# A change to a kernel

A Trainium2 kernel in Tile. Each change is traced through the code before it is run; then its result is given, and at the end why.

## The inputs

From the reference program:

~~~python
D_MODEL = 2048
BATCH = 1
SEQ = 512
DEPTH = 2
EPS = 1e-6
GRID_W = 64
HEAD_DIM = 128
ATTN_HEADS = D_MODEL // 256
KV_HEADS = max(1, ATTN_HEADS // 4)
ATTN_WIDTH = ATTN_HEADS * HEAD_DIM
KV_WIDTH = KV_HEADS * HEAD_DIM
Q_BLOCK = 128
ROPE_THETA = 10000.0
ROPE_HALF = HEAD_DIM // 2
LRU_WIDTH = D_MODEL // 2
LRU_BLOCKS = 8
LRU_BLOCK = LRU_WIDTH // LRU_BLOCKS
LRU_C = 8.0
CONV_W = 4
CONV_PAD = (2, 1)
EVEN_IN = ATTN_WIDTH + 2 * KV_WIDTH + ATTN_WIDTH + 2 * LRU_WIDTH
EVEN_MIX = ATTN_WIDTH + LRU_WIDTH
MLSTM_HEADS = 8
MLSTM_V_DIM = D_MODEL // MLSTM_HEADS
MLSTM_QK_DIM = MLSTM_V_DIM // 2
MLSTM_WIDTH = MLSTM_HEADS * MLSTM_V_DIM
MLSTM_QK_WIDTH = MLSTM_HEADS * MLSTM_QK_DIM
MLSTM_CHUNK = 128
N_GATE_SETS = 4
ODD_IN = 2 * MLSTM_QK_WIDTH + 3 * MLSTM_WIDTH + N_GATE_SETS * MLSTM_HEADS
N_EVEN = (DEPTH + 1) // 2
N_ODD = DEPTH // 2
kernel_name = 'hybrid_gqa_rglru_mlstm_encoder'
~~~

The reference program's inputs, by name, type and shape:

~~~text
x: float32 [1, 512, 2048]
norm_gain: float32 [2, 2048]
final_gain: float32 [2048]
even_w_in: float32 [1, 2048, 4608]
even_w_out: float32 [1, 2048, 2048]
q_norm_gain: float32 [1, 128]
k_norm_gain: float32 [1, 128]
conv_w: float32 [1, 4, 1024]
conv_b: float32 [1, 1024]
lru_wa: float32 [1, 2, 8, 128, 128]
lru_ba: float32 [1, 2, 1024]
lru_wx: float32 [1, 2, 8, 128, 128]
lru_bx: float32 [1, 2, 1024]
lru_lambda: float32 [1, 2, 1024]
odd_w_in: float32 [1, 2048, 8224]
odd_gate_bias: float32 [1, 4, 8]
odd_norm_gain: float32 [1, 2048]
odd_w_out: float32 [1, 2048, 2048]
~~~

## The kernel

This version passes the check below. Parts that the changes do not touch are left out, as marked.

~~~python
from collections import deque
from contextlib import ExitStack
import numpy as np
import concourse.bacc as bacc
import concourse.bass as bass
import concourse.tile as tile
from concourse import mybir
from concourse.bass_utils import run_bass_kernel_spmd
F32 = mybir.dt.float32
F32R = mybir.dt.float32r
I32 = mybir.dt.int32
AF = mybir.ActivationFunctionType
ALU = mybir.AluOpType
AX = mybir.AxisListType
P = 128
S = 512
D = 2048
NT = S // P
KT = D // P
NCH = KT // 2
EPS = 1e-6
# ... lines 22 to 27 stand in the diff
PB_GF = 136
PB_COLS = 152
class Builder:
    def __init__(self, ctx, tc, a):
        self.tc, self.nc, self.a = tc, tc.nc, a
# ... lines 33 to 35 left out
        self.wp = ent(tc.tile_pool(name="wts", bufs=3))
        self.wq = ent(tc.tile_pool(name="wops", bufs=4))
        self.sp = ent(tc.tile_pool(name="slots", bufs=NSLOT))
        self.hp = ent(tc.tile_pool(name="halves", bufs=8))
        self.mp = ent(tc.tile_pool(name="small", bufs=4))
        self.bank = ent(tc.tile_pool(name="bulk", bufs=4, space=mem.PSUM))
        self.aux = ent(tc.tile_pool(name="aux", bufs=4, space=mem.PSUM))
        self.dp = ent(tc.tile_pool(name="dram", bufs=1, space=mem.DRAM))
        self.lanes = [deque(), deque()]
        self.later = deque()
        self.ts = None
        self.held = False
        self.uid = 0
    def name(self, s):
        self.uid += 1
        return f"{s}{self.uid}"
    def slot(self, s, dt=F32):
        return self.sp.tile([P, SLOT], dt, tag="slot", name=self.name(s))
    def slot2(self, s, dt=F32):
        return self.slot(s, dt)[:, 0:1024].rearrange("p (a b) -> p a b", a=2)
    def half(self, s, dt=F32):
        return self.hp.tile([P, 512], dt, tag="half", name=self.name(s))
    def psum(self, s, dt=F32):
        return self.aux.tile([P, 512], dt, tag="aux", name=self.name(s))
    def small(self, n, s, bufs=4):
# ... lines 61 to 63 left out
    def add(self, lane, gen):
        self.lanes[lane].append(gen)
    def pump(self, lane, n=1):
        q = self.lanes[lane]
        while n > 0 and q:
# ... lines 69 to 73 left out
    def drain_until(self, lane, cond):
        while not cond():
            assert self.lanes[lane], "nothing left to wait for"
            self.pump(lane)
# ... lines 78 to 104 left out
    def log1p_exp_neg_abs(self, x, n):
# ... lines 106 to 109 left out
        nc.scalar.activation(e, ab, AF.Exp, scale=-1.0)
# ... lines 111 to 120 left out
    def split(self, h, l, x):
        self.nc.scalar.copy(h, x)
        self.nc.vector.tensor_sub(l, x, h.bitcast(F32))
# ... lines 124 to 127 left out
    def tr_split(self, oh, ol, xh, xl, view=None):
        for src, dst, eng in ((xh, oh, self.nc.scalar.copy), (xl, ol, self.nc.vector.tensor_copy)):
# ... lines 130 to 135 left out
    def mm3(self, out, ah, al, bh, bl, start=True, stop=True):
        self.mm(out, ah, bh, start=start, stop=False)
        self.mm(out, ah, bl, start=False, stop=False)
        self.mm(out, al, bh, start=False, stop=stop)
    def load_consts(self):
# ... lines 141 to 147 left out
        ps = self.psum("warm")
        for _ in range(12):
            self.mm(ps[:, 0:P], self.ones, self.ones, start=True, stop=True)
        self.rcol = self.const([P, NT], "rcol")
        self.rB = self.const([P, S], "rB")
        self.r2 = self.const([P, NT], "r2")
# ... lines 154 to 170 left out
    def emit_load(self, i):
        if i >= len(self.steps) or i in self.raw:
            return
        g, c = self.steps[i]
        if g.get("ld"):
            g["ld"](c)
        raw = self.wp.tile([P, 2, 512], F32, tag="raw", name=self.name("raw"))
        if g["lay"] in ("W7", "last"):
            r4 = raw.rearrange("p a (j f) -> p (a j) f", j=2)
            k = 2 * g["order"][c]
            self.nc.sync.dma_start(out=r4, in_=g["w"][k * P:(k + 4) * P, :].rearrange("(j p) f -> p j f", p=P))
            if g["lay"] == "last":
                self.raw[i], self.raw[i + 1] = r4, None
                return
            s = self.w7_sums(r4)
            for j in range(2):
                self.raw[i + j] = r4[:, 2 * j:2 * j + 2, :], s[:, j]
            return
        if i == 0:
            for j in range(2):
                self.nc.sync.dma_start(out=self.xraw[0][:, j, :], in_=self.a["xT"][j * P:(j + 1) * P, :])
# ... lines 192 to 198 stand in the diff
        g, c = self.steps[i]
        if i == 0:
            self.first_split(g)
            return
        if g.get("pre"):
            g["pre"](c)
# ... lines 205 to 210 stand in the diff
        wh = self.wq.tile([P, 2, 512], F32R, tag="wh", name=self.name("wh"))
        wl = self.wq.tile([P, 2, 512], F32R, tag="wl", name=self.name("wl"))
        if g["lay"] == "last":
            wh, wl = (t.rearrange("p a (j f) -> p (a j) f", j=2) for t in (wh, wl))
        self.split(wh, wl, raw)
        self.wsp[i] = (wh, wl)
    def first_split(self, g):
        raw = self.raw.pop(0)
        wh = self.wq.tile([P, 2, 512], F32R, tag="wh", name=self.name("wh"))
        wl = self.wq.tile([P, 2, 512], F32R, tag="wl", name=self.name("wl"))
        for part in g["first"]():
            self.split(wh[:, part, :], wl[:, part, :], raw[:, part, :])
        self.wsp[0] = (wh, wl)
    def bulk_mm(self, g, ps, xs, ws, b, c):
        (xh, xl), (wh, wl) = xs, ws
        f = slice(b * P, (b + 1) * P)
        for j in range(2):
            st = c == 0 and j == 0
            sp = c == NCH - 1 and j == 1
            if g["lay"] == "T":
                self.mm3(ps.rearrange("p (t s) -> p t s", t=2), wh[:, j, f], wl[:, j, f], xh[:, j], xl[:, j], st, sp)
            else:
                t, h = b // 2, slice(b % 2 * P, b % 2 * P + P)
                self.mm3(ps, xh[:, j, t, h], xl[:, j, t, h], wh[:, j, :], wl[:, j, :], st, sp)
    def ahead(self, i, loads, splits):
# ... lines 236 to 242 stand in the diff
        self.steps = [(g, c) for g in groups for c in range(NCH)]
        self.raw, self.wsp = {}, {}
        self.nload = self.nsplit = 0
        self.ahead(0, 2, 1)
        i = 0
# ... lines 248 to 253 stand in the diff
            while self.later:
                self.evac_later()
            if g["lay"] == "last":
                self.run_last(g, i)
                i += NCH
                continue
            for c in range(NCH):
                self.ahead(i, 3, 2)
                g["c"] = c
                ws = self.wsp.pop(i)
                for b in range(4):
# ... lines 265 to 271 stand in the diff
                        g["evac"](b, g["ps"][b])
                    if g.get("after"):
                        g["after"]()
                    self.pump(0)
                self.pump(1)
# ... lines 277 to 286 stand in the diff
            po.tensor_tensor(out=s[:, :, q, :], in0=x, in1=y, op=op)
        return s
    def w7_ops(self, raw, s):
        wh = self.wq.tile([P, 8, P], F32R, tag="wh", name=self.name("wh"))
        wl = self.wq.tile([P, 8, P], F32R, tag="wl", name=self.name("wl"))
# ... lines 292 to 297 stand in the diff
        ts = self.slot("ts")[:, 0:1024].rearrange("p (q s) -> p q s", q=4)
        po.tensor_tensor(out=ts[:, 0, :], in0=x[:, 1, 0, :], in1=x[:, 0, 0, :], op=ALU.subtract)
        po.tensor_tensor(out=ts[:, 2, :], in0=x[:, 1, 1, :], in1=x[:, 1, 0, :], op=ALU.subtract)
        po.tensor_tensor(out=ts[:, 1, :], in0=x[:, 1, 1, :], in1=ts[:, 0, :], op=ALU.subtract)
        po.tensor_tensor(out=ts[:, 3, :], in0=x[:, 0, 1, :], in1=ts[:, 1, :], op=ALU.subtract)
        bh, bl = self.ops7("b")
        self.split(*(b.rearrange("p (t j) s -> p t j s", t=2) for b in (bh, bl)), x)
        ops = {"B": (bh, bl)}
        self.ts_split()
        self.ts = ops, ts
        if not later:
            self.ts_split()
        return ops
    def ts_split(self):
        if self.ts:
            (ops, ts), self.ts = self.ts, None
            ops["T"] = self.ops7("t")
            self.split(*ops["T"], ts)
    def ops7(self, n):
        return [self.slot(n + w, F32R)[:, 0:1024].rearrange("p (q s) -> p q s", q=4) for w in "hl"]
    def cols7(self, ps, b, hf):
        p4 = ps.rearrange("p (q s) -> p q s", q=4)
        return p4[:, 0:2, :] if b == 3 else p4[:, 1:3, :] if hf else p4[:, 0:4:3, :]
    def run_w7(self, g, i):
        beside = g["f"] % 2 == 0
        pool, tag = (self.bank, "bulk") if beside else (self.aux, "aux")
        if not beside:
            self.drain_until(0, lambda: not self.held)
        ps = [None] * 4
        def product(n, c):
            a, kind, q, b, hf = self.W7[n]
            wh, wl = self.wsp[i + c]
            xh, xl = g["x"](c)[kind]
            out = self.cols7(ps[b], b, hf)
            xh, xl = (t[:, q, :].rearrange("p (q s) -> p q s", q=2) for t in (xh, xl))
            last = c == NCH - 1 and (b == 3 or hf == 1)
            self.mm3(out, wh[:, a, :], wl[:, a, :], xh, xl, c == 0 and hf == 0, last)
        for c in range(NCH):
            self.ahead(i + c, 4, 3)
            if c == 0:
                ps = [pool.tile([P, 512], F32, tag=tag, name=self.name("s7")) for _ in range(4)]
            for n in range(7):
                product(n, c)
            if c == NCH - 1:
                self.later.extend((g, b, ps[b]) for b in ((0, 1, 3, 2) if g.get("plain") else (1, 2, 3, 0)))
            self.wsp.pop(i + c)
            if c < NCH - 1:
                self.evac_later()
            if beside and c % 3 == 1:
# ... lines 347 to 352 stand in the diff
            (self.w7_plain if g.get("plain") else self.w7_evac)(g, b, ps)
    def w7_plain(self, g, b, ps):
        v = self.nc.vector
# ... lines 356 to 375 stand in the diff
        x = self.xres[g["f"]].rearrange("p f (t h s) -> p (f t) h s", t=2, h=2)
        p0, p1 = self.cols7(ps, b, 0), self.cols7(ps, b, 1)
        if b == 0:
            u = self.half("w7u")
            self.nc.scalar.copy(u, ps)
            u0, u1 = self.cols7(u, 0, 0), self.cols7(u, 0, 1)
            po.tensor_tensor(out=x[:, 0], in0=x[:, 0], in1=u0, op=ALU.add)
            v.tensor_add(u1, u0, u1)
            po.tensor_tensor(out=x[:, 1:4], in0=x[:, 1:4], in1=u1.unsqueeze(1).to_broadcast([P, 3, 2, P]),
                             op=ALU.add)
            g["evac"]()
        elif b == 1:
            v.tensor_add(x[:, 2:4], x[:, 2:4], p1.unsqueeze(1).to_broadcast([P, 2, 2, P]))
            v.tensor_add(x[:, 0], x[:, 0], p0)
        elif b == 2:
            v.tensor_add(x[:, 1:4:2], x[:, 1:4:2], p1.unsqueeze(1).to_broadcast([P, 2, 2, P]))
            v.tensor_add(x[:, 1], x[:, 1], p0)
        else:
            v.tensor_add(x[:, 2], x[:, 2], p0)
class Layer1(Builder):
    def x_load(self, src):
        def f(c):
            t = self.slot2("xr")
# ... lines 399 to 405 left out
    def x_split(self, c, lst, goff):
        for _ in self.x_parts(c, lst, goff):
            pass
    def x_parts(self, c, lst, goff):
        nc = self.nc
        raw = self.xraw.pop(c)
        h, l = self.slot2("xh", F32R), self.slot2("xl", F32R)
        for j in range(2):
            k = 2 * c + j
            gcol = self.pb[:, goff + k:goff + k + 1]
            nc.scalar.activation(h[:, j, :], raw[:, j, :], AF.Copy, scale=gcol)
            nc.vector.scalar_tensor_tensor(out=l[:, j, :], in0=raw[:, j, :], scalar=gcol,
                                           in1=h[:, j, :].bitcast(F32), op0=ALU.mult, op1=ALU.subtract)
            yield j
        lst.append(tuple(t.rearrange("p j (t s) -> p j t s", t=2) for t in (h, l)))
        for j in range(2):
            self.square_acc(raw[:, j, :], raw[:, j, :], c == 0 and j == 0)
    def x7_split(self, c, lst, goff):
        raw = self.xraw.pop(c)
        xg = self.slot2("xg")
# ... lines 426 to 429 left out
        lst.append(self.x7_ops(xg, c < NCH - 1))
# ... lines 431 to 439 left out
    def row_rsqrt(self, dst, tiles, more=None):
# ... lines 441 to 443 left out
        for i, tt in enumerate(tiles):
# ... lines 445 to 450 left out
    def stats_gen(self):
# ... lines 452 to 454 left out
        yield
        self.rope_tables()
        yield
        self.lam_prep()
        yield
    def row_bcast(self, col, n):
        scr = self.dp.tile([NT, P], F32, tag=n, name=n)
        self.nc.sync.dma_start(out=scr.rearrange("t p -> p t"), in_=col)
        self.nc.sync.dma_start(out=self.rB.rearrange("p (t q) -> p t q", t=NT), in_=scr.partition_broadcast(P))
    def stats2(self):
        v = self.nc.vector
        ms = self.row_rsqrt(self.r2, range(NT))
        v.tensor_mul(self.ms2, ms, self.r2)
        v.tensor_scalar(out=self.r2s, in0=self.r2, scalar1=SCALE, scalar2=None, op0=ALU.mult)
        self.row_bcast(self.r2, "rscr2")
# ... lines 470 to 529 left out
        for tt in range(NT):
# ... lines 531 to 537 left out
        for tt in range(NT):
# ... lines 539 to 568 left out
        for tt in range(NT + 2):
# ... lines 570 to 674 left out
    def lru_gen(self, i):
# ... lines 676 to 678 left out
        hl, wh, wl = [None] * 2, [None] * 2, [None] * 2
        rr, ii = [None] * 2, [None] * 2
        def conv(j):
# ... lines 682 to 684 left out
            nc.scalar.activation(xc[:, j, :], xp[:, j, 0:512], AF.Identity,
                                 bias=pb[:, PB_CB + b:PB_CB + b + 1],
                                 scale=pb[:, PB_CW + 4 * b:PB_CW + 4 * b + 1])
# ... lines 688 to 754 left out
    def mix_split(self, c):
        for ln in (0, 1):
            if c not in self.mixed:
                self.drain_until(ln, lambda: c in self.mixed or not self.lanes[ln])
# ... lines 759 to 770 left out
    def out1_evac(self, f):
        def evac():
            self.nc.sync.dma_start(
                out=self.x2d[2 * f * P:(2 * f + 2) * P, :].rearrange("(j p) s -> p j s", p=P),
                in_=self.xres.pop(f))
        return evac
class Layer2(Layer1):
    def gates_load(self):
        nc = self.nc
        raw = self.half("wgr").rearrange("p (k f) -> p k f", k=KT)
# ... lines 781 to 787 left out
    def gates_gen(self, g0):
        nc, v = self.nc, self.nc.vector
        self.held = True
        ps = self.psum("gt")
        out = ps.rearrange("p (t s) -> p t s", t=2)
        for c in range(NCH):
            while g0.get("c", -1) < c:
                yield
            xh, xl = g0["x"](c)
            for j in range(2):
                w = self.wg[c // 4][:, (2 * c + j) % 8, :]
                self.mm(out, w, xh[:, j], start=c + j == 0, stop=False)
                self.mm(out, w, xl[:, j], start=False, stop=c == NCH - 1 and j == 1)
            yield
        self.stats2()
        yield
        gt = self.half("gtT")
        nc.scalar.copy(gt[0:64], ps[0:64, :])
        self.held = False
        yield
        ps = self.psum("gt")
        for tt in range(NT):
            self.tr(ps[:, tt * 64:(tt + 1) * 64], gt[0:64, tt * P:(tt + 1) * P], self.ident[0:64, 0:64])
        raw = self.half("gtr")[:, 0:256].rearrange("p (t f) -> p t f", t=NT)
# ... lines 812 to 814 left out
        for tt in range(NT):
            v.scalar_tensor_tensor(out=g[:, tt, :], in0=g[:, tt, :], scalar=self.r2[:, tt:tt + 1],
# ... lines 817 to 828 left out
        yield
        rows = []
        for w in range(2):
# ... lines 832 to 834 left out
            rows.append(pt)
# ... lines 836 to 849 left out
        nc.scalar.activation(em, em, AF.Exp, scale=-1.0)
        v.tensor_scalar(out=F, in0=M, scalar1=-1.0, scalar2=None, op0=ALU.mult)
        self.negm = self.dp.tile([16, S], F32, tag="negm", name="negm")
        nc.sync.dma_start(out=self.negm[0:8, :], in_=F[0:8])
        nc.sync.dma_start(out=self.negm[8:16, :], in_=F[32:40])
        yield
        cols = []
        for w in range(2):
# ... lines 858 to 861 left out
            cols.append(pt)
        self.acol = self.const([P, NT, 40], "acol")
        self.ecol = self.const([P, NT, 40], "ecol")
        nc.scalar.copy(self.acol, cols[0][:, 0:256].rearrange("p (t f) -> p t f", t=NT)[:, :, 0:40])
        for tt in range(NT):
            v.tensor_scalar(out=self.ecol[:, tt, :], in0=cols[1][:, tt * 64:tt * 64 + 40],
                            scalar1=self.ms2[:, tt:tt + 1], scalar2=None, op0=ALU.mult)
        yield
    def qk_store(self, p, w, t):
        d = self.dp.tile([P, 2, S], F32, tag=f"qkd{p}{w}", name=f"qkd{p}{w}")
        self.nc.sync.dma_start(out=d, in_=t)
        self.qk[p, w] = d
    def qk_evac(self, p):
        def f(b, ps):
            if b % 2 == 0:
                self.qkt = self.slot2("qkt")
# ... lines 878 to 880 left out
        return f
    def z7_evac(self, f):
        def evac(t):
            for j in range(2):
                self.nc.gpsimd.tensor_tensor(out=t[:, j, :], in0=t[:, j, :], in1=self.rB, op=ALU.mult)
# ... lines 886 to 903 stand in the diff
            self.need_h(p)
            hb = self.hfb[p][tt // 2][:, tt % 2, :]
            s = self.half("sig")
            self.nc.scalar.activation(s, ps, AF.Sigmoid, scale=self.r2[:, tt:tt + 1])
            self.nc.vector.tensor_mul(hb, hb, s)
        return f
    def h_norm(self, p):
        nc = self.nc
        ssq, r = self.small(8, "ssqh", 2), self.small(8, "rh", 2)
        hfb, parts = self.hfb.pop(p), []
        for tt in range(NT):
            for h in range(2):
                s = self.half("hsq")[:, 0:256]
                nc.scalar.activation(s, hfb[tt // 2][:, tt % 2, h * 256:(h + 1) * 256], AF.Square,
                                     accum_out=ssq[:, 2 * tt + h:2 * tt + h + 1])
            if tt % 2:
                yield parts
        self.mean_rsqrt(r, ssq, 256, 8)
        for t in hfb:
            hh, hl = self.slot2("hh", F32R), self.slot2("hl", F32R)
            for i in range(2):
                for h in range(2):
                    c = 4 * len(parts) + 2 * i + h
                    o, l, x = (y[:, i, h * 256:(h + 1) * 256] for y in (hh, hl, t))
                    nc.scalar.activation(o, x, AF.Copy, scale=r[:, c:c + 1])
                    nc.vector.scalar_tensor_tensor(out=l, in0=x, scalar=r[:, c:c + 1], in1=o.bitcast(F32),
                                                   op0=ALU.mult, op1=ALU.subtract)
            parts.append((hh, hl))
            yield parts
# ... lines 933 to 938 stand in the diff
        nc.scalar.activation(z, z, AF.Silu)
# ... lines 940 to 945 stand in the diff
            t = self.slot2("hT")
            if p < 3:
                z = [self.half("zt") for _ in range(2)]
                for j in range(2):
                    nc.sync.dma_start(out=z[j], in_=self.zTd[(2 * c + j) * P:(2 * c + j + 1) * P, :])
            for j in range(2):
                k = 2 * c + j
                f = slice((k - 4 * p) * P, (k - 4 * p + 1) * P)
                ps = [self.psum("hT", F32R) for _ in range(2)]
                for w in range(2):
                    for tt in range(NT):
                        self.tr(ps[w][:, tt * P:(tt + 1) * P], hs[tt // 2][w][:, tt % 2, f], self.identr)
                gn = self.pb[:, PB_GN + k:PB_GN + k + 1]
                nc.scalar.activation(t[:, j, :], ps[0].bitcast(F32), AF.Copy, scale=gn)
                nc.vector.scalar_tensor_tensor(out=t[:, j, :], in0=ps[1].bitcast(F32), scalar=gn, in1=t[:, j, :],
                                               op0=ALU.mult, op1=ALU.add)
                if p < 3:
                    nc.gpsimd.tensor_tensor(out=t[:, j, :], in0=t[:, j, :], in1=z[j], op=ALU.mult)
                yield
            if p == 3:
                self.h3[c] = t
                continue
            nc.sync.dma_start(out=self.hTd[2 * c * P:(2 * c + 2) * P, :].rearrange("(j p) s -> p j s", p=P), in_=t)
            self.hT_stored.add(c)
    def need_h(self, p):
        if p not in self.h_done:
            self.drain_until(0, lambda: p in self.h_done)
    def head_gen(self, p, e):
        nc, v = self.nc, self.nc.vector
        h = 2 * p + e
        raw = self.slot2("qkr")
        for w in range(2):
            nc.sync.dma_start(out=raw[:, w, :], in_=self.qk[p, w][:, e, :])
        nm, dg = self.slot2("nm"), self.slot2("dg")
# ... lines 980 to 984 left out
        yield
        q, k = self.slot2("q2", F32R), self.slot2("k2", F32R)
        for w, t in enumerate((q, k)):
            self.split(t[:, 0, :], t[:, 1, :], raw[:, w, :])
        wA = [self.slot("wA", F32R) for _ in range(2)]
        wB = [self.slot("wB", F32R) for _ in range(2)]
        wC = self.slot("wC", F32R)
# ... lines 992 to 995 left out
        for j in range(NT):
            lo, hi = j * P, (j + 1) * P
            ps = self.psum("ST")
            js = slice(lo, hi)
            self.mm3(ps, k[:, 0, js], k[:, 1, js], q[:, 0, :], q[:, 1, :])
            dd = self.slot("dd")
            nf, nb = 512 - lo, hi
# ... lines 1003 to 1008 left out
            if lo:
                nc.scalar.activation(dd[:, nf:nf + lo], nm[:, 1, 0:lo], AF.Exp, bias=ab)
            rs = self.r2s[:, j:j + 1]
            v.scalar_tensor_tensor(out=dd[:, 0:nf], in0=ps[:, lo:512], scalar=rs, in1=dd[:, 0:nf],
# ... lines 1013 to 1015 left out
            self.split(wf[j][0], wf[j][1], dd[:, 0:nf])
            self.split(wb[j][0], wb[j][1], dd[:, nf:nf + nb])
            yield
        if e == 0:
            self.hfb[p] = [self.slot2("hfb") for _ in range(2)]
        for i in range(NT):
            pf, pk = self.psum("nf"), self.psum("nb")
            for j in range(i + 1):
                vv = self.v2[p, j]
                c = slice((i - j) * P, (i - j + 1) * P)
                self.mm3(pf[:, 0:258], wf[j][0][:, c], wf[j][1][:, c], vv[:, 0, e, :], vv[:, 1, e, :],
                         j == 0, j == i)
            for j in range(i, NT):
                vv = self.v2[p, j]
                c = slice(i * P, (i + 1) * P)
                self.mm3(pk[:, 0:258], wb[j][0][:, c], wb[j][1][:, c], vv[:, 0, e, :], vv[:, 1, e, :],
# ... lines 1032 to 1035 left out
                v.scalar_tensor_tensor(out=st[:, d:d + 1], in0=ps[:, 256:257], scalar=st[:, d:d + 1],
                                       in1=self.ecol[:, i, 32 * d + h:32 * d + h + 1], op0=ALU.max, op1=ALU.max)
            v.reciprocal(st[:, 2:4], st[:, 0:2])
            hb = self.hfb[p][i // 2][:, i % 2, e * 256:(e + 1) * 256]
            nc.scalar.activation(hb, pf[:, 0:256], AF.Copy, scale=st[:, 2:3])
            v.scalar_tensor_tensor(out=hb, in0=pk[:, 0:256], scalar=st[:, 3:4], in1=hb, op0=ALU.mult, op1=ALU.add)
# ... lines 1042 to 1047 stand in the diff
        if c >= 6:
            self.hs.append(self.x7_ops(self.h3.pop(c), c < NCH - 1))
            return
        for ln in (0, 1):
            if c not in self.hT_stored:
                self.drain_until(ln, lambda: c in self.hT_stored or not self.lanes[ln])
        raw = self.slot2("hTr")
        self.nc.sync.dma_start(out=raw, in_=self.hTd[2 * c * P:(2 * c + 2) * P, :]
                               .rearrange("(j p) s -> p j s", p=P))
        self.hs.append(self.x7_ops(raw, True))
    def h_op(self, c, j, hf):
        return tuple(t[:, 2 * hf + j, :] for t in self.hs[c]["B"])
    def out2_evac(self, f):
        def evac():
            x = self.xres[f]
            for j in range(2):
                k = 2 * f + j
                self.out2_square(k, slice(0, S))
                self.nc.scalar.activation(x[:, j, :], x[:, j, :], AF.Copy,
                                          scale=self.pb[:, PB_GF + k:PB_GF + k + 1])
            self.nc.sync.dma_start(out=self.x3d[2 * f * P:(2 * f + 2) * P, :].rearrange("(j p) s -> p j s", p=P),
                                   in_=self.xres.pop(f))
        return evac
# ... lines 1071 to 1083 left out
    def run_last(self, g, i0):
        nc, v = self.nc, self.nc.vector
        for c in range(NCH):
            self.ahead(i0 + c, 1, 0)
        gf = self.slot("gfrow")[:, 0:256]
        nc.sync.dma_start(out=gf, in_=self.a["gf_row"].partition_broadcast(P))
        for i in range(7):
            self.xres[i] = self.slot2("xres")
            nc.sync.dma_start(out=self.xres[i], in_=self.x3d[2 * i * P:(2 * i + 2) * P, :]
                                .rearrange("(j p) s -> p j s", p=P))
        def rows():
            ps = [self.psum("bk") for _ in range(2)]
            for k in range(KT):
                wh, wl = self.wsp[i0 + k // 4 * 2]
                xh, xl = self.h_op(k // 2, k % 2, 0)
                for b in range(2):
                    f = slice(b * P, (b + 1) * P)
                    self.mm3(ps[b][:, 0:256], wh[:, k % 4, f], wl[:, k % 4, f], xh, xl, k == 0, k == KT - 1)
# ... lines 1102 to 1104 left out
        def rows_norm(sq):
            r = self.small(2, "r3", 2)
            self.row_rsqrt(r, (0, 1), sq)
            yield
            rb = spread(r, 2)
            for n, i in enumerate((0, 1, 2, 7, 3, 4, 5, 6)):
# ... lines 1111 to 1116 left out
                else:
                    scale(n, i, slice(0, 256), rb)
            yield
# ... lines 1120 to 1133 left out
        def scale(n, i, cs, rb):
# ... lines 1135 to 1138 left out
        def columns(u, between):
            ps = self.psum("bk")[:, 0:256]
            ts = slice(u * P, (u + 1) * P)
            for k in range(KT):
                if k in (1, 7):
                    next(between)
                wh, wl = self.wsp[i0 + k // 4 * 2]
                xh, xl = self.h_op(k // 2, k % 2, 1)
                self.mm3(ps, xh[:, ts], xl[:, ts], wh[:, k % 4, :], wl[:, k % 4, :], k == 0, k == KT - 1)
# ... lines 1148 to 1158 left out
        def columns_norm(u, ps, s):
            t = self.slot("x3c")[:, 0:256]
# ... lines 1161 to 1164 left out
            yield
            rb = spread(r, 1)
            cs = slice(256 + u * P, 256 + (u + 1) * P)
            for i in range(7):
                scale(i, i, cs, rb)
# ... lines 1170 to 1172 left out
            yield
# ... lines 1174 to 1177 left out
        for _ in columns_norm(1, columns(1, step), s):
            pass
    def build(self):
        a = self.a
        self.qraw, self.qT, self.xpad, self.gate, self.mixv, self.mixd = {}, {}, {}, {}, {}, {}
        self.gate_done, self.value_done, self.mixed = set(), set(), set()
        self.xres, self.xraw, self.x1s, self.x2s, self.ms, self.hs = {}, {}, [], [], [], []
        self.qk, self.v2, self.hfb = {}, {}, {}
        self.h_done, self.hT_stored = set(), set()
        self.rq = [self.const([P, 16], f"rq{g}") for g in range(2)]
# ... lines 1188 to 1194 stand in the diff
        def grp(w, lo, lay, x, evac, **kw):
            return dict(w=w[:, lo:lo + 512], lay=lay, x=x, evac=evac, **kw)
        def kv_pre(c):
            self.x_split(c, self.x1s, PB_G1)
            if c == 3:
                self.more_consts()
            if c == NCH - 1:
                add(0, self.stats_gen())
        def qk_pre(c):
            if c == 0:
                self.gates_load()
                add(0, self.gates_gen(QK0))
            self.x7_split(c, self.x2s, PB_G2)
        def x2(c):
            return tuple(t.rearrange("p (t j) s -> p j t s", t=2) for t in self.x2s[c]["B"])
        x1 = self.x1s.__getitem__
        mx, hx = self.ms.__getitem__, self.hs.__getitem__
        add = self.add
        groups = [grp(w1, 1024, "tok", x1, self.kv_evac, pre=kv_pre, ld=self.x_load(a["xT"]),
                      first=lambda: self.x_parts(0, self.x1s, PB_G1),
                      after=lambda: add(0, self.k_gen()))]
# ... lines 1216 to 1225 left out
        L = [grp(w1, 2560 + 512 * g, "T", x1, self.xlru_evac(g), after=after_lru(g)) for g in range(2)]
        Q = [grp(w1, 512 * g, "tok", x1, self.q_evac(g), after=after_q(g)) for g in range(2)]
        GA = [grp(w1, 1536 + 512 * g, "T", x1, self.gate_evac(2 * g)) for g in range(2)]
        GL = [grp(w1, 3584 + 512 * g, "T", x1, self.gate_evac(4 + 2 * g)) for g in range(2)]
        groups += [Q[0], L[0], L[1], Q[1], GL[0], GL[1], GA[0], GA[1]]
        order = [0, 1, 4, 5, 6, 7, 2, 3]
        built = iter(order)
# ... lines 1233 to 1240 left out
        groups[-1]["pre"] = early
        groups += [dict(w=wo1[:, 256 * f:256 * f + 256], lay="W7", f=f, order=order, x=mx, evac=self.out1_evac(f),
                        pre=self.res_pre(f, a["xT"], None if f else late)) for f in range(8)]
        QK0 = grp(w2, 0, "T", x2, self.qk_evac(0), wqk=(0, 1024), pre=qk_pre, ld=self.x_load(self.x2d))
        def s7(lo, n, evac):
            return dict(w=w2[:, lo:lo + 256], lay="W7", f=n, order=range(NCH), x=self.x2s.__getitem__, plain=True,
                        evac=evac)
        def after_v(p):
            def f():
                add(0, self.head_gen(p, 0))
                add(0, self.head_gen(p, 1))
            return f
# ... lines 1253 to 1265 stand in the diff
        def early2(c):
            if c >= 2:
                h_next()
        def late2(c):
            if c >= 6:
                h_next()
        groups[-1]["pre"] = early2
        groups += [dict(w=wo2[:, 256 * f:256 * f + 256], lay="W7", f=f, order=range(NCH), x=hx,
                        evac=self.out2_evac(f), pre=self.res_pre(f, self.x2d, None if f else late2))
                   for f in range(7)]
        groups.append(dict(w=wo2[:, 1792:2048], lay="last", order=range(NCH), pre=self.res_pre(7, self.x2d)))
        self.run_steps(groups)
    def w_chunk(self, g, c):
        if "wqk" in g:
            lo = g["wqk"]
            w = self.a["odd_w_in"][2 * c * P:(2 * c + 2) * P, :]
            return [w[:, l:l + 256].rearrange("(j p) f -> p j f", p=P) for l in lo]
        return super().w_chunk(g, c)
    def emit_load(self, i):
        if i < len(self.steps) and "wqk" in self.steps[i][0]:
            g, c = self.steps[i]
            if g.get("ld"):
                g["ld"](c)
            raw = self.wp.tile([P, 2, 512], F32, tag="raw", name=self.name("raw"))
# ... lines 1290 to 1296 left out
def _build(arrays):
    nc = bacc.Bacc("TRN2", target_bir_lowering=False, num_devices=1,
                   dynamic_dma_scratch_size=1024)
    a = {n: nc.dram_tensor(f"in_{n}_dram", arrays[n].shape, F32, kind="ExternalInput").ap() for n in _INS}
    a["out"] = nc.dram_tensor("out_dram", (D, S), F32, kind="ExternalOutput").ap()
    a["outc"] = nc.dram_tensor("outc_dram", (256, 256), F32, kind="ExternalOutput").ap()
# ... lines 1303 to 1307 left out
def _rope_tables():
    t = np.arange(S)
# ... lines 1310 to 1318 left out
def kernel(**inputs):
    i = {k: np.asarray(v) for k, v in inputs.items()}
    x = i["x"][0]
    def cols(v):
        return v.reshape(-1, P).T
    def cols2(v):
        return v.reshape(2, 8, P).transpose(2, 1, 0).reshape(P, 16)
    params = np.concatenate(
        [cols2(i["lru_ba"][0]), cols2(i["lru_bx"][0]), cols2(i["lru_lambda"][0]),
         i["conv_w"][0].reshape(4, 8, P).transpose(2, 1, 0).reshape(P, 32), cols(i["conv_b"][0]),
         cols(i["norm_gain"][0]), cols(i["norm_gain"][1]), cols(i["odd_norm_gain"][0]),
         cols(i["final_gain"])], axis=1)
# ... lines 1331 to 1336 left out
    arrays = {
        "xT": np.ascontiguousarray(x.T),
# ... lines 1339 to 1354 left out
    out = np.ascontiguousarray(res.results[0]["out_dram"].T)
    out[256:, D - 256:] = res.results[0]["outc_dram"]
    return out.reshape(1, S, D)
~~~

## The check

Each version is built for the chip and then run in the instruction-level simulator with its race detector on. The run must end, and the outputs must be finite and agree with the reference within bounds. A version can fail by a data race, a semaphore race, a deadlock, NaN or inf, wrong values, a read of memory that it has not written, or a refusal by the build. The simulator fills memory that was never written with NaN and refuses most reads of bytes that still belong to an earlier tile. Tile gives a tile its slot at its first write; tiles of one tag take their slots in the order in which the code first writes them, while other ready work may be reordered; a deadlock over slots is found when the kernel is built.

## Change 1, to the kernel above

~~~diff
--- before.py
+++ after.py
@@ -22,6 +22,9 @@
 SCALE = 128 ** -0.5
 NEG = -1e30
 SLOT = 1032
+O7, V7 = (0, 1), ()
+TURNS = (0,1,3)
+STD = 'V0 V1 V2 V3 O2 O3'
 NSLOT = 37
 PB_BA, PB_BX, PB_LAM, PB_CW, PB_CB = 0, 16, 32, 48, 80
 PB_G1, PB_G2, PB_GN = 88, 104, 120
@@ -192,7 +195,7 @@
                 self.nc.sync.dma_start(out=raw[:, j, :], in_=self.w_chunk(g, c)[:, j, :])
         else:
             self.nc.sync.dma_start(out=raw, in_=self.w_chunk(g, c))
-        self.raw[i] = raw
+        self.raw[i] = (raw, self.w7_sums(raw, 1)) if g["lay"] == "W7c" else raw
     def emit_split(self, i):
         if i >= len(self.steps):
             return
@@ -205,6 +208,9 @@
         raw = self.raw.pop(i)
         if g["lay"] == "W7":
             self.wsp[i] = self.w7_ops(*raw)
+            return
+        if g["lay"] == "W7c":
+            self.wsp[i] = self.w7c_ops(*raw)
             return
         if raw is None:
             return
@@ -236,7 +242,9 @@
         while self.nload <= i + loads:
             self.emit_load(self.nload)
             self.nload += 1
-        while self.nsplit <= i + splits:
+        def room():
+            return sum(2 if g["lay"] == "W7c" else 1 for g, _ in self.steps[i:self.nsplit + 1]) <= 4
+        while self.nsplit <= i + splits and room():
             self.emit_split(self.nsplit)
             self.nsplit += 1
     def run_steps(self, groups):
@@ -248,6 +256,10 @@
         for g in groups:
             if g["lay"] == "W7":
                 self.run_w7(g, i)
+                i += NCH
+                continue
+            if g["lay"] == "W7c":
+                self.run_w7c(g, i)
                 i += NCH
                 continue
             g["ps"] = [None] * 4
@@ -265,7 +277,7 @@
                     if c == 0:
                         g["ps"][b] = self.bank.tile([P, 512], F32, tag="bulk", name=self.name("bk"))
                     self.bulk_mm(g, g["ps"][b], g["x"](c), ws, b, c)
-                    if c < NCH - 1 and (b == 1 or b == 3 and g.get("busy")):
+                    if c < NCH - 1 and b in g.get("turns", (1,)):
                         self.pump(0)
                 if c == NCH - 1:
                     for b in range(4):
@@ -277,10 +289,10 @@
                 i += 1
     W7 = ((0, "B", 0, 0, 0), (5, "T", 1, 0, 1), (2, "B", 1, 1, 0), (6, "T", 2, 1, 1),
           (7, "B", 3, 2, 0), (4, "T", 0, 2, 1), (3, "T", 3, 3, 0))
-    def w7_sums(self, raw):
+    def w7_sums(self, raw, n=2):
         po = self.nc.gpsimd
-        s = self.slot("w7s")[:, 0:1024].rearrange("p (c q f) -> p c q f", c=2, q=4)
-        r = raw.rearrange("p (c j) (h f) -> p c j h f", c=2, h=2)
+        s = self.slot("w7s")[:, 0:1024].rearrange("p (c q f) -> p c q f", c=n, q=4)
+        r = raw.rearrange("p (c j) (h f) -> p c j h f", c=n, h=2)
         a11, a21, a12, a22 = (r[:, :, j, h, :] for j in range(2) for h in range(2))
         for q, x, y, op in ((0, a21, a22, ALU.add), (2, a11, a21, ALU.subtract),
                             (1, s[:, :, 0, :], a11, ALU.subtract), (3, a12, s[:, :, 1, :], ALU.subtract)):
@@ -292,6 +304,13 @@
         self.split(wh[:, 0:4, :], wl[:, 0:4, :], raw.rearrange("p j (h f) -> p (j h) f", h=2))
         self.split(wh[:, 4:8, :], wl[:, 4:8, :], s)
         return wh, wl
+    def w7c_ops(self, raw, s):
+        ops = []
+        for x in (raw.rearrange("p j (h f) -> p (j h) f", h=2), s[:, 0]):
+            h, l = (self.wq.tile([P, 4, 256], F32R, tag=t, name=self.name(t)) for t in ("wh", "wl"))
+            self.split(h, l, x)
+            ops.append((h, l))
+        return ops
     def x7_ops(self, raw, later=False):
         po = self.nc.gpsimd
         x = raw.rearrange("p j (t s) -> p t j s", t=2)
@@ -347,6 +366,32 @@
                 self.pump(0)
         if g.get("after"):
             g["after"]()
+    def run_w7c(self, g, i):
+        self.drain_until(0, lambda: not self.held)
+        ps = [None] * 2
+        def products(u, c):
+            for a, kind, q, b, hf in self.W7:
+                wh, wl = (t[:, a % 4, :].rearrange("p (q s) -> p q s", q=2) for t in self.wsp[i + c][a // 4])
+                xh, xl = (t[:, q, u * P:(u + 1) * P] for t in g["x"](c)[kind])
+                last = c == NCH - 1 and (b == 3 or hf == 1)
+                self.mm3(self.cols7(ps[u][b], b, hf), xh, xl, wh, wl, c == 0 and hf == 0, last)
+        for c in range(NCH):
+            self.ahead(i + c, 2, 1)
+            for u in range(2):
+                if c == 0:
+                    while u and self.later:
+                        self.evac_later()
+                    pool, tag = ((self.bank, "bulk"), (self.aux, "aux"))[u]
+                    ps[u] = [pool.tile([P, 512], F32, tag=tag, name=self.name("s7")) for _ in range(4)]
+                products(u, c)
+                if c == NCH - 1:
+                    part = dict(plain=True, cols=True, evac=lambda x, u=u: g["evac"](u, x))
+                    self.later.extend((part, b, ps[u][b]) for b in (0, 1, 3, 2))
+                    while u == 0 and self.later:
+                        self.evac_later()
+            self.wsp.pop(i + c)
+        if g.get("after"):
+            g["after"]()
     def evac_later(self):
         if self.later:
             g, b, ps = self.later.popleft()
@@ -356,20 +401,22 @@
         p0, p1 = self.cols7(ps, b, 0), self.cols7(ps, b, 1)
         if b == 0:
             g["out"], g["u"] = self.slot2("x7"), self.half("w7u")
-        x = g["out"].rearrange("p f (t h s) -> p (f t) h s", t=2, h=2)
+        x = g["out"].rearrange("p t (f h s) -> p f t h s" if g.get("cols") else "p f (t h s) -> p f t h s",
+                               h=2, s=P)
+        x11, x12, x21, x22 = (x[:, f, t] for f in range(2) for t in range(2))
         u0, u1 = self.cols7(g["u"], 0, 0), self.cols7(g["u"], 0, 1)
         if b == 0:
             self.nc.scalar.copy(g["u"], ps)
             v.tensor_add(u1, u0, u1)
         elif b == 1:
-            v.tensor_add(x[:, 0], u0, p0)
-            v.tensor_add(x[:, 3], u1, p1)
+            v.tensor_add(x11, u0, p0)
+            v.tensor_add(x22, u1, p1)
         elif b == 3:
-            v.tensor_add(x[:, 2], x[:, 3], p0)
+            v.tensor_add(x21, x22, p0)
         else:
-            v.tensor_add(x[:, 1], u1, p1)
-            v.tensor_add(x[:, 3], x[:, 3], p1)
-            v.tensor_add(x[:, 1], x[:, 1], p0)
+            v.tensor_add(x12, u1, p1)
+            v.tensor_add(x22, x22, p1)
+            v.tensor_add(x12, x12, p0)
             g["evac"](g.pop("out"))
     def w7_evac(self, g, b, ps):
         v, po = self.nc.vector, self.nc.gpsimd
@@ -886,18 +933,47 @@
             self.nc.scalar.activation(t, t, AF.Silu)
             self.nc.sync.dma_start(out=self.zTd[2 * f * P:(2 * f + 2) * P, :].rearrange("(j p) s -> p j s", p=P), in_=t)
         return evac
+    def o7_evac(self, p):
+        def evac(u, x):
+            for t in range(2):
+                self.nc.scalar.activation(x[:, t, :], x[:, t, :], AF.Sigmoid, scale=self.r2[:, 2 * t + u:2 * t + u + 1])
+            d = self.dp.tile([P, 2, S], F32, tag=f"og{p}{u}", name=f"og{p}{u}")
+            self.nc.sync.dma_start(out=d, in_=x)
+            self.og[p, u] = d
+        return evac
+    def v7_evac(self, p):
+        def evac(u, x):
+            for t in range(2):
+                self.nc.scalar.activation(x[:, t, :], x[:, t, :], AF.Copy, scale=self.r2[:, 2 * t + u:2 * t + u + 1])
+            d = self.dp.tile([P, 2, S], F32, tag=f"vd{p}{u}", name=f"vd{p}{u}")
+            self.nc.sync.dma_start(out=d, in_=x)
+            self.vd[p, u] = d
+        return evac
+    def v_gen(self, p):
+        nc = self.nc
+        for u in range(2):
+            x = self.slot2("vr")
+            nc.sync.dma_start(out=x, in_=self.vd[p, u])
+            for th in range(2):
+                t = self.v_tile(p, 2 * th + u)
+                self.split(t[:, 0, :, 0:256], t[:, 1, :, 0:256], x[:, th, :].rearrange("p (h d) -> p h d", h=2))
+        yield
+    def v_tile(self, p, tt):
+        t = self.v2[p, tt] = self.slot("vv", F32R).rearrange("p (w h d) -> p w h d", w=2, h=2)
+        self.nc.gpsimd.memset(t[:, 0, :, 256:258].bitcast(F32), 1.0)
+        self.nc.gpsimd.memset(t[:, 1, :, 256:258].bitcast(F32), 0.0)
+        return t
     def v_evac(self, p):
         def f(tt, ps):
             nc = self.nc
-            t = self.slot("vv", F32R).rearrange("p (w h d) -> p w h d", w=2, h=2)
+            if p > 0:
+                self.need_h(p - 1)
+            t = self.v_tile(p, tt)
             r = self.r2[:, tt:tt + 1]
             v2 = ps.rearrange("p (h d) -> p h d", h=2)
             nc.scalar.activation(t[:, 0, :, 0:256], v2, AF.Copy, scale=r)
             nc.vector.scalar_tensor_tensor(out=t[:, 1, :, 0:256], in0=v2, scalar=r,
                                            in1=t[:, 0, :, 0:256].bitcast(F32), op0=ALU.mult, op1=ALU.subtract)
-            nc.gpsimd.memset(t[:, 0, :, 256:258].bitcast(F32), 1.0)
-            nc.gpsimd.memset(t[:, 1, :, 256:258].bitcast(F32), 0.0)
-            self.v2[p, tt] = t
         return f
     def o_evac(self, p):
         def f(tt, ps):
@@ -933,6 +1009,7 @@
     def z_evac(self, b, ps):
         nc = self.nc
         c = 6 + b // 2
+        self.need_h(3)
         self.drain_until(1, lambda: c in self.h3)
         t, z = self.h3[c][:, b % 2, :], self.half("z3")
         nc.vector.tensor_mul(z, ps, self.rB)
@@ -940,6 +1017,14 @@
         nc.vector.tensor_mul(t, t, z)
     def hT_gen(self, p):
         nc = self.nc
+        if (p, 0) in self.og:
+            for u in range(2):
+                s = self.slot2("og")
+                nc.sync.dma_start(out=s, in_=self.og[p, u])
+                for t in range(2):
+                    hb = self.hfb[p][t][:, u, :]
+                    nc.gpsimd.tensor_tensor(out=hb, in0=hb, in1=s[:, t, :], op=ALU.mult)
+                yield
         for hs in self.h_norm(p):
             yield
         for c in (2 * p, 2 * p + 1):
@@ -1042,6 +1127,8 @@
             yield
         if e == 1:
             self.h_done.add(p)
+            if (p, 0) in self.og:
+                self.add(1, self.hT_gen(p))
             for j in range(NT):
                 self.v2.pop((p, j))
     def h_split(self, c):
@@ -1188,7 +1275,7 @@
         self.x2d = self.dp.tile([D, S], F32, tag="x2d", name="x2d")
         self.hTd = self.dp.tile([D, S], F32, tag="hTd", name="hTd")
         self.zTd = self.dp.tile([D, S], F32, tag="zTd", name="zTd")
-        self.h3 = {}
+        self.h3, self.og, self.vd = {}, {}, {}
         self.x3d = self.dp.tile([D, S], F32, tag="x3d", name="x3d")
         self.load_consts()
         w1, wo1, w2, wo2 = a["even_w_in"], a["even_w_out"], a["odd_w_in"], a["odd_w_out"]
@@ -1253,13 +1340,23 @@
         SQ = [s7(1024 * w + 256 * p, 2 * (p - 1) + w, lambda t, p=p, w=w: self.qk_store(p, w, t))
               for p in range(1, 4) for w in range(2)]
         SZ = [s7(6144 + 256 * f, 6 + f, self.z7_evac(f)) for f in range(6)]
-        Z3 = grp(w2, 6144 + 1536, "T", x2, self.z_evac, busy=True)
+        Z3 = grp(w2, 6144 + 1536, "T", x2, self.z_evac, turns=TURNS)
         V = [grp(w2, 2048 + 512 * p, "tok", x2, self.v_evac(p), after=after_v(p)) for p in range(4)]
         O = [grp(w2, 4096 + 512 * p, "tok", x2, self.o_evac(p), after=lambda p=p: add(1, self.hT_gen(p)))
              for p in range(4)]
         for g in V + O:
-            g["busy"] = True
-        groups += [QK0] + SQ + SZ + [V[0], V[1], O[0], V[2], O[1], V[3], O[2], O[3], Z3]
+            g["turns"] = TURNS
+        def w7c(lo, evac):
+            return dict(w=w2[:, lo:lo + 512], lay="W7c", order=range(NCH), x=self.x2s.__getitem__, evac=evac)
+        SC = [w7c(2048 + 512 * p, self.v7_evac(p)) for p in V7] + [w7c(4096 + 512 * p, self.o7_evac(p)) for p in O7]
+        def reload():
+            for p in V7:
+                add(0, self.v_gen(p))
+                add(0, self.head_gen(p, 0))
+                add(0, self.head_gen(p, 1))
+        if SC:
+            SC[-1]["after"] = reload
+        groups += [QK0] + SQ + SZ + SC + [{"V": V, "O": O}[t[0]][int(t[1])] for t in STD.split()] + [Z3]
         h_built = iter(range(NCH))
         def h_next():
             self.h_split(next(h_built))
~~~

### Trace

1. The diff, hunk by hunk.
- Constants `O7, V7 = (0, 1), ()`, `TURNS`, `STD`.
- `emit_load` and `emit_split` get a layout `W7c`: sums are made at load (tag slot), operands at split (tags wh, wl).
- `ahead` stops splitting when `room()` exceeds 4.
- `run_steps` dispatches `run_w7c`; pump points come from `turns`.
- `w7_sums` takes a count. `w7c_ops` makes two wh and two wl tiles per chunk.
- `run_w7c` uses four bulk and four aux banks.
- `w7_plain` gets a second output view.
- `o7_evac`, `v7_evac`, `v_gen` and `v_tile` are new; DRAM tags `og{p}{u}`. `v_evac` calls `need_h(p - 1)`.
- `z_evac` calls `need_h(3)`. `hT_gen` multiplies by the stored gates. `head_gen` queues `hT_gen`.
- The groups become SC (O0, O1), then V0 V1 V2 V3 O2 O3 Z3.

2. Shapes of the new operands. `raw` is [P,2,512]; `"p j (h f) -> p (j h) f"` with h=2 gives [P,4,256]. `w7_sums(raw, 1)` gives s of [P,1,4,256], and `s[:, 0]` is [P,4,256]. Both match the wh tile [P,4,256], 4096 bytes, the size that tag already has. Products index `wsp[i + c][a // 4]` and `a % 4`: raw blocks for a<4, sums for 4..7, as in `w7_ops`.

3. Is the swapped product right? In `run_w7`, weights are stationary and 256 tokens move. Here x `[:, q, u*P:(u+1)*P]` (128 columns) is stationary and 256 features move, viewed as 2x128, into `cols7`, also 2x128. The W7 table is unchanged, so bank b holds the transposed product. Output view: `"p t (f h s) -> p f t h s"` gives x12 = (f0, t1) and x21 = (f1, t0), the same block names as the old indices 1 and 2. Order b = 0, 1, 3, 2: x22 = u1+p1, then x21 = x22+p0, then x22 += p1, unchanged. The tokens of (t, u) are tile 2t+u; the scale column is `2 * t + u`, and `hfb[p][t][:, u, :]` is tile 2t+u too. Values agree.

4. PSUM flags. Start is set for c=0, hf=0 only; each of banks 0 to 2 gets hf=0 first and hf=1 after, in disjoint columns. The Trainium skill's PSUM page states that a first matmul clears the whole bank's bits, so the hf=1 columns are overwritten on first touch. Bank 3 has one group. Correct.

5. Bank tiles. For SC0, c=0: u=0 takes four bulk tiles; SZ4 used bulk and was evacuated during SZ5. u=1 takes aux, which SZ5 (f=11, odd) still owes; `while u and self.later` empties that first. At c=7, u=0's parts are queued and emptied at once, while u=1's stay in `later`. SC1's u=1 empties them before taking aux; V0's `while self.later` empties the last. No pump occurs inside `run_w7c`, and `held` is drained at its head. No cycle over banks.

6. wq (four per tag) and raw (three). SZ5 at c=6: steps 6, 7, SC0.0 sum to 1+1+2 = 4, so SC0.0 splits; loads reach SC0.2, so raws 0, 1, 2 exist and 0 is then released. At c=7: load SC0.3 with 1, 2 unsplit, three raws; a split of 1 would make 1+2+2 = 5 and is refused. At SC0 c=0: 2+2 = 4, so chunk 1 splits. A middle trip, c=3, has chunks 3 and 4: four wh. Last trip of SC1: 2+1. Each step's own operands are always split before use. Fits.

7. Slots during SC, 37. x2s holds 4 x 8 = 32. At SZ5 c=7 three w7s are live: 35; SZ5's x7 result makes 36. In SC proper, at most two w7s and one x7: 35. Fits.

8. Slots after SC: does the new order overflow? T operands die with SC1, leaving 16 B. `v_evac(p)` first runs `need_h(p - 1)`, so only one set of four vv tiles lives. A head at its j loop holds nm, dg, q2, k2, wA x2, wB x2, wC, dd: 10, plus hfb 2. Beside a head, `hT_gen` holds at most 5 (four hh/hl with hT, or with one remaining hfb). Thus head(1,1) beside hT(0): 16+4+10+2+5 = 37, exactly the pool.

9. Could a further hfb pair be live then? Assume nine yields per head by the printed loops, with lines 69-73 and 980-984 left out. Two heads take about 18 pumps; V0's c=7 gives one and V1 gives 7 x 3 = 21, so head 0 ends at chunk 5 and hT(0) starts there. Its ten yields get three pumps in V1 and seven in V2, so its hh/hl are finished as V2 ends. Head 2 begins at V2's end: 16+4+1+2+3 = 26. hT(1) then advances through V3 with head 2: up to 37. At O2 c=0, hT(1) has one yield left (5 slots), hfb2 is 2, and head(3,0) is in its j loop with no hfb3 yet: 16+4+5+2+10 = 37. hfb3 appears only after the j loop, when nm, dg, q2, k2 and dd are gone. head(3,1) starts after hT(1) is done: 34. Tight, but each count fits on the printed lines.

10. Removed order: O0 and O1 formerly gated hfb in `o_evac`. Now `hT_gen(p)` is queued after `self.h_done.add(p)`, when hfb is fully written, and multiplies it on gpsimd before `h_norm` reads it. Operands are in SBUF, legal there. `og[1, 1]` is stored at V0's start, before any head ends. DRAM tiles are Tile's, so store and load are ordered.

11. Other reads. `r2` is set by `stats2` before `held` falls, so `o7_evac` reads it written. `v_tile` stores `v2` before the split parts are written, but `after_v` adds heads only after all four. The memsets cover columns 256 to 258, the split covers 0 to 256. If the heads of `p - 1` are unfinished, `need_h` finds lane 0 non-empty, since `after_v(p - 1)` filled it. `v7_evac` and `v_gen` never run, and `reload` is a no-op. Z3's `h_split` calls start with hT(2) stored, as O2 and O3 still precede it.

12. Weighing: no race or value fault appears; Tile orders all new accesses. The riskiest place is the slot pool, reaching 37 of 37; `need_h(p - 1)` in `v_evac` closes it, with the lane pace resting partly on omitted lines. A slot deadlock is the main residual; a pass is forecast.

Verdict before the run: it passes the check (chance of passing: 77 in 100).

### Result

The version passed the check.

## Why change 1 passed

A near version deadlocked:

~~~text
DeadlockException: Deadlock detected!
Tile wB1851_12684 (needed by I-12801, InstTensorTensor from kernel.py::125) is waiting for a slot of tag 'slot' of pool 'slots' (bufs=37); all of that tag's slots are held by bh1048_6574, bh1057_6621, bh1067_6671, bh1083_6765, bh1093_6822, bh1103_6879, bh1113_6936, bh1123_6995, bl1049_6575, bl1058_6622, bl1068_6672, bl1084_6766, bl1094_6823, bl1104_6880, bl1114_6937, bl1124_6996, dd1867_12791, dg1837_12628, hfb1805_12444, hfb1806_12445, hh1841_12647, hh1857_12727, hl1842_12648, hl1858_12728, nm1836_12627, vv1756_12140, vv1757_12145, vv1758_12150, vv1759_12155, vv1862_12767, vv1863_12772, vv186 [cut]
[cut]
~~~

From that version to this one:

~~~diff
--- before.py
+++ after.py
@@ -24,4 +24,5 @@
 SLOT = 1032
 O7, V7 = (0, 1), ()
+TURNS = (0,1,3)
 STD = 'V0 V1 V2 V3 O2 O3'
 NSLOT = 37
@@ -277,5 +278,5 @@
                         g["ps"][b] = self.bank.tile([P, 512], F32, tag="bulk", name=self.name("bk"))
                     self.bulk_mm(g, g["ps"][b], g["x"](c), ws, b, c)
-                    if c < NCH - 1 and (b == 1 or b == 3 and g.get("busy")):
+                    if c < NCH - 1 and b in g.get("turns", (1,)):
                         self.pump(0)
                 if c == NCH - 1:
@@ -966,4 +967,6 @@
         def f(tt, ps):
             nc = self.nc
+            if p > 0:
+                self.need_h(p - 1)
             t = self.v_tile(p, tt)
             r = self.r2[:, tt:tt + 1]
@@ -1338,10 +1341,10 @@
               for p in range(1, 4) for w in range(2)]
         SZ = [s7(6144 + 256 * f, 6 + f, self.z7_evac(f)) for f in range(6)]
-        Z3 = grp(w2, 6144 + 1536, "T", x2, self.z_evac, busy=True)
+        Z3 = grp(w2, 6144 + 1536, "T", x2, self.z_evac, turns=TURNS)
         V = [grp(w2, 2048 + 512 * p, "tok", x2, self.v_evac(p), after=after_v(p)) for p in range(4)]
         O = [grp(w2, 4096 + 512 * p, "tok", x2, self.o_evac(p), after=lambda p=p: add(1, self.hT_gen(p)))
              for p in range(4)]
         for g in V + O:
-            g["busy"] = True
+            g["turns"] = TURNS
         def w7c(lo, evac):
             return dict(w=w2[:, lo:lo + 512], lay="W7c", order=range(NCH), x=self.x2s.__getitem__, evac=evac)
~~~

The place most easily broken is the 37-slot pool between `V1` and `V3`. The near version shows this: `wB1851_12684` waits for tag 'slot' with every slot held.

The printed holders include 16 `bh`/`bl`, `dd`, `dg`, two `hfb`, four `hh`/`hl`, `nm`, the four `vv1756` to `vv1759`, then `vv1862`, `vv1863` and a further cut `vv`. So a second `vv` set was already taking slots while a head still needed the first. If the cut part holds the rest of that set, 25 + 8 = 33, and four of the five `wA`/`wB`/`wC` tiles would make 37; that part is likely, not printed. The head cannot finish without `wB`, and its own `vv` tiles cannot be released until it finishes.

In the passing version `self.need_h(p - 1)` comes before `t = self.v_tile(p, tt)`, so every slot write of the older heads precedes the first `vv` of the next set. The rule stands under "The check": a slot is given at first write, and one tag's first writes follow code order. `TURNS=(0,1,3)` also raises the pumps per chunk from two to three, so the heads are further on when the evacuation begins. No run with only one of the two changes is shown.

On a chip. No chip run of this version is shown, and a pass in the simulator leaves that open.

The trace in hindsight. The forecast was right. Step 8 decided it: one `vv` set through `need_h(p - 1)`, and a count of at most 16+4+10+2+5 = 37. The message confirms its 16 B tiles. Its ten tiles for a head are an overcount: the message's holders stand in name order and include no `k2` or `q2` while a `wB` is still unwritten, so in that head the ten were never all live at once, and "exactly the pool" is an upper bound.

Step 7 is false in "SZ5's x7 result makes 36": at `c == NCH - 1`, `run_w7` only extends `self.later`. That x7 is written at SC0 c=0 after chunk 1 is split, with two sums live, so 32+2+1 = 35.

The other numbers, step 9 apart, recount. Step 9 rested on left-out pump lines and an assumed pace; its nine yields per head, 1+4+4, do stand in the printed code. The pass settles that the build finds no slot cycle, but it does not confirm the pace or the exact peak.

To carry over. When groups are reordered so that one generator's tiles outlive the next group's evacuation, count the shared slots with both sets live, and look for a line that finishes the older user before the first write of the newer set.
